# A change to a kernel

A Trainium2 kernel in raw Bass. Each change is traced through the code before it is run; then its result is given, and at the end why.

## The inputs

From the reference program:

~~~python
D_MODEL = 1024
BATCH = 1
SEQ = 512
DEPTH = 2
N_META = 16
D_FF = 4 * D_MODEL
GDN_HEADS = 4
GDN_DK = 128
GDN_DV = 128
GDN_CONV = 4
GDN_CHUNK = 64
SB_HEADS = 8
SB_DH = 64
SB_BLOCK = 128
HG_HEADS = 8
HG_DK = D_MODEL // HG_HEADS
HG_DV = D_MODEL // HG_HEADS
HG_CHUNK = 64
N_EVEN = (DEPTH + 1) // 2
N_ODD = DEPTH // 2
DN_ALPHA = float((2 * DEPTH) ** 0.25)
DN_BETA = float((8 * DEPTH) ** -0.25)
LN_EPS = 1e-5
RMS_EPS = 1e-6
L2_EPS = 1e-6
GDN_QK_W = GDN_HEADS * GDN_DK
GDN_V_W = GDN_HEADS * GDN_DV
SB_W = SB_HEADS * SB_DH
AB_SPLITS = (GDN_QK_W, GDN_QK_W, GDN_V_W, GDN_V_W, GDN_HEADS, GDN_HEADS, SB_W, SB_W, SB_W)
AB_IN = sum(AB_SPLITS)
AB_OUT_IN = GDN_V_W + SB_W
HG_K_W = HG_HEADS * HG_DK
HG_V_W = HG_HEADS * HG_DV
C_SPLITS = (HG_K_W, HG_K_W, HG_V_W, HG_V_W)
C_IN = sum(C_SPLITS)
kernel_name = "hybrid_gdn_stickbreak_hgrn2_deepnorm"
_drawn_inputs = setup_inputs
def setup_inputs(seed: int = 0) -> dict:
    key = jax.random.key(seed)
    ks = jax.random.split(key, 18)
    nrm = lambda k, shape, scale: jax.random.normal(k, shape, jnp.float32) * scale
    x = nrm(ks[0], (BATCH, SEQ, D_MODEL), 1.0)
    meta_tokens = nrm(ks[1], (N_META, D_MODEL), 1.0)
    ab_w_in = nrm(ks[2], (N_EVEN, D_MODEL, AB_IN), D_MODEL ** -0.5)
    ab_conv_w = nrm(ks[3], (N_EVEN, GDN_CONV, 2 * GDN_QK_W + GDN_V_W), GDN_CONV ** -0.5)
    ab_a_log = jnp.log(jax.random.uniform(ks[4], (N_EVEN, GDN_HEADS), jnp.float32, 1.0, 16.0))
    dt = jnp.exp(jax.random.uniform(ks[5], (N_EVEN, GDN_HEADS), jnp.float32, math.log(1e-3), math.log(1e-1)))
    ab_dt_bias = dt + jnp.log(-jnp.expm1(-dt))
    ab_gnorm_g = 1.0 + nrm(ks[6], (N_EVEN, GDN_DV), 0.02)
    ab_w_out = nrm(ks[7], (N_EVEN, AB_OUT_IN, D_MODEL), (AB_OUT_IN ** -0.5) * DN_BETA)
    c_w_in = nrm(ks[8], (N_ODD, D_MODEL, C_IN), D_MODEL ** -0.5)
    c_lb_raw = nrm(ks[9], (DEPTH, HG_K_W), 0.1)
    c_gnorm_g = 1.0 + nrm(ks[10], (N_ODD, HG_DV), 0.02)
    c_w_out = nrm(ks[11], (N_ODD, HG_V_W, D_MODEL), (HG_V_W ** -0.5) * DN_BETA)
    ln_mix_g = 1.0 + nrm(ks[12], (DEPTH, D_MODEL), 0.02)
    ln_mix_b = nrm(ks[13], (DEPTH, D_MODEL), 0.02)
    mlp_w1 = nrm(ks[14], (DEPTH, D_MODEL, D_FF), D_MODEL ** -0.5)
    mlp_w2 = nrm(ks[15], (DEPTH, D_FF, D_MODEL), (D_FF ** -0.5) * DN_BETA)
    ln_ffn_g = 1.0 + nrm(ks[16], (DEPTH, D_MODEL), 0.02)
    ln_ffn_b = nrm(ks[17], (DEPTH, D_MODEL), 0.02)
    return {"x": x, "meta_tokens": meta_tokens, "ab_w_in": ab_w_in, "ab_conv_w": ab_conv_w,
            "ab_a_log": ab_a_log, "ab_dt_bias": ab_dt_bias, "ab_gnorm_g": ab_gnorm_g, "ab_w_out": ab_w_out,
            "c_w_in": c_w_in, "c_lb_raw": c_lb_raw, "c_gnorm_g": c_gnorm_g, "c_w_out": c_w_out,
            "ln_mix_g": ln_mix_g, "ln_mix_b": ln_mix_b, "mlp_w1": mlp_w1, "mlp_w2": mlp_w2,
            "ln_ffn_g": ln_ffn_g, "ln_ffn_b": ln_ffn_b}
def setup_inputs(seed=0):
    import zlib
    import numpy as np
    out = dict(_drawn_inputs(seed))
    spreads = {}
    factors = {'meta_tokens': 3.397,
     'ab_a_log': 3.828,
     'ab_gnorm_g': 23.311,
     'c_lb_raw': 8.0,
     'c_gnorm_g': 22.654}
    for name, (base, spread) in spreads.items():
        noise = np.random.default_rng([zlib.crc32(name.encode()), seed]).standard_normal(out[name].shape)
        drawn = base * np.exp(spread * noise) if base else spread * noise
        out[name] = jnp.asarray(drawn.astype(out[name].dtype))
    for name, factor in factors.items():
        out[name] = (out[name] * factor).astype(out[name].dtype)
    return out
~~~

## The kernel

This version passes the check below. Parts that the changes do not touch are left out, as marked.

~~~python
from contextlib import ExitStack
import concourse.bass as bass
from concourse import mybir
ALU = mybir.AluOpType
ACT = mybir.ActivationFunctionType
F32 = mybir.dt.float32
F32R = mybir.dt.float32r
BF16 = mybir.dt.bfloat16
P = 128
D = 1024
KT = D // P
SEQ, N_META = 512, 16
T = SEQ + N_META
HALF = T // 2
N_FULL = T // P
TAIL = T - N_FULL * P
DEPTH = 2
GH = 4
SH, SD = 8, 64
HH = 8
COLS = 256
ALPHA = float((2 * DEPTH) ** 0.25)
LN_EPS, RMS_EPS, L2_EPS = 1e-5, 1e-6, 1e-6
EXP_LN = "natural_log_exp_and_others"
LEVELS = [1, 2, 4, 8, 16, 32, 64]
NEG = -1e30
C_GE, C_SUFFIX, C_NEG, C_LEVEL = 0, P, 2 * P, 3 * P
C_SEL = C_LEVEL + len(LEVELS) * P
C_ALL = C_SEL + GH * P
P_LNG, P_LNB = 0, 4 * KT
P_CONV = 8 * KT
P_LB = P_CONV + 12 * 4
P_GN = P_LB + 2 * HH
P_ALL = P_GN + 2
ZW = 1376
Z_PARTS = [(0, 0, 512, 0), (1, 128, 400, 512), (0, 512, 16, 912), (4, 512, 16, 928),
           (2, 256, 272, 944), (3, 384, 160, 1216)]
Z_BANKS = [(0, 0, 512), (1, 512, 432), (2, 944, 432)]
QPAD = T + 16
KH = T - P
FILLED = 3
STEPS = 2 * KT
N_CONST_LOADS = 6
PHASES = [("qkv", 6), ("z0", 2), ("qk", 4), ("v0", 2), ("out0", 4), ("mlp0", 32),
          ("f", 4), ("v1", 4), ("q1", 4), ("z1", 4), ("out1", 4), ("mlp1", 32)]
N_STAGES = sum(n for _, n in PHASES)
def _counts():
    at, stages, feature, evacs = {}, 0, 0, 1
    for name, n in PHASES:
        at[name] = (stages, feature, evacs)
        stages += n
        if name not in ("v0", "v1"):
            feature += n
            evacs += n // 2 + n // 4 if name.startswith("mlp") else n
    at["end"] = (stages, feature, evacs)
    return at
AT = _counts()
def z_where(col):
    for bank, first, n in Z_BANKS:
        if first <= col < first + n:
            return bank, col - first
def z_runs(tile, q0, q1):
    return [(c + max(s, q0) - s, max(s, q0), min(s + n, q1) - max(s, q0))
            for j, s, n, c in Z_PARTS if j == tile and max(s, q0) < min(s + n, q1)]
class Signal:
    def __init__(self, sem, per=1, step=1):
        self.sem, self.per, self.step = sem, per, step
    def at(self, i, k=None):
        k = self.per - 1 if k is None else k
        return i * (self.per * self.step) + (k + 1) * self.step
class HeadSignal:
    def __init__(self, both, a, together):
        self.sem, self.both, self.a, self.together = both.sem, both, a, together
    def at(self, i, k=None):
        per = self.both.per // 2
        k = per - 1 if k is None else k
        return self.both.at(i, self.a * per + k if self.together else 2 * k + self.a)
class HeadBuffers:
    FIRST, SECOND = 3 * T + 5 * SEQ, 5 * SEQ + P + 4
    def __init__(self, first, second):
        self.b, self.k, self.e = (first[:, x * T:(x + 1) * T] for x in range(3))
        rest = first[:, 3 * T:self.FIRST]
        self.ee, self.kt = (rest[:, x * 2 * SEQ:(x + 1) * 2 * SEQ].rearrange("p (s t) -> p s t", s=2) for x in range(2))
        self.qt = rest[:, 4 * SEQ:5 * SEQ].rearrange("p (s t) -> p s t", s=2)
        self.scores, kh_turned, states, self.kh = (second[:, x * SEQ:(x + 1) * SEQ] for x in range(4))
        self.kh_turned, self.states = (x.rearrange("p (c t) -> p c t", c=4) for x in (kh_turned, states))
        self.v = second[:, 4 * SEQ:5 * SEQ + P].rearrange("p (c t) -> p c t", c=5)
        self.decay = second[:, 5 * SEQ + P:5 * SEQ + P + 3]
def hybrid_trunk(nc, h_in, wstream, wgate, consts, hmasks, params, gate_params, out):
    ctx = ExitStack()
    with ctx:
        def levels(n):
            return [(x, x + 1) for x, m in enumerate(LEVELS[1:]) if 2 * m <= n]
        def sb(name, shape, dt=F32, c=ctx):
            return c.enter_context(nc.sbuf_tensor(name, shape, dt))
        def sig(name, per=1, step=1):
            return Signal(ctx.enter_context(nc.semaphore(name)), per, step)
        def head_sigs(name, per=1, together=False):
            both = sig(name, 2 * per)
            return [HeadSignal(both, a, together) for a in range(2)]
        PS = ctx.enter_context(nc.psum_tensor("banks", [P, 8, 512], F32))
# ... lines 102 to 110 left out
        ident = sb("ident", [P, P])
# ... lines 112 to 116 left out
        ones = sb("ones", [P, P])
        ones_d = sb("ones_d", [P, P])
        ones_h = sb("ones_h", [P, P])
        small = sb("small", [P, 4])
        eps_ln, eps_rms = small[:, 0:1], small[:, 1:2]
        gp = sb("gp", [GH, 3])
        lbt = sb("lbt", [P, 8, HH])
        lb, one_minus_lb = lbt[:, 0, :], lbt[:, 1, :]
        m0 = ExitStack()
        qkv = sb("qkv", [P, 12, T], c=m0)
        zqk = sb("zqk", [P, 3 * GH, T], c=m0)
        z0, qk = zqk[:, 0:GH, :], zqk[:, GH:3 * GH, :]
        con = sb("con", [P, C_ALL], c=m0)
        mask_in = qkv[:, 0:5, :].rearrange("p c (a t) -> p (c a) t", a=2)
        ge_mask = con[:, C_GE:C_GE + P]
        suffix = con[:, C_SUFFIX:C_SUFFIX + P]
        def level_mask(n, l):
            return con[0:n, C_LEVEL + l * P:C_LEVEL + l * P + n]
        def heads(ap, n):
            return ap.rearrange("p (o n) -> p o n", o=1).broadcast_to((n, GH, n))
        def sel_of(a):
            return con[0:GH, C_SEL + a * P:C_SEL + (a + 1) * P]
        ga = ExitStack()
        wg = sb("wg", [P, KT, 36], c=ga)
        beta = sb("beta", [GH, T], c=ga)
        gcum = sb("gcum", [GH, T], c=ga)
        colg = sb("colg", [P, N_FULL + 1, 2, GH], c=ga)
        cv = ExitStack()
        conv_in = sb("conv_in", [P, 2, T + 3], c=cv)
        conv_acc = sb("conv_acc", [P, 2, T], c=cv)
        nrm_a = sb("nrm_a", [P, 2, 2, T], c=cv)
        gtmp = sb("gtmp", [GH, 3, T], c=cv)
        cv.close()
        lp = ExitStack()
        kS, qS, vS, GB, BB, DM, MT, TT, TM, XS, AT0, KD, VB, EG, SS = (
            sb(n, [P, GH, P], c=lp) for n in ("kS", "qS", "vS", "GB", "BB", "DM", "MT", "TT", "TM", "XS", "AT0",
                                              "KD", "VB", "EG", "SS"))
        RR, VN = GB, MT
        ML = sb("ML", [P, 2, GH, P], c=lp)
        gsm = sb("gsm", [P, 6, GH], c=lp)
        gcol, bcol, gdiff, kd4, eg4, nb4 = (gsm[:, x, :] for x in range(6))
        gsel = sb("gsel", [GH, 2, P], c=lp)
        lp.close()
        ga.close()
        at = ExitStack()
        vt = sb("vt", [P, 5, SH * SD], c=at)
        sq_k = sb("sq_k", [P, 640], c=at)
        sq_q = sb("sq_q", [P, QPAD], c=at)
        sq_v = sb("sq_v", [P, 5, P], c=at)
        zs = sb("zs", [P, 2, ZW], c=at)
        sp = sb("sp", [P, 2, ZW], c=at)
        at.close()
        nb = ExitStack()
        nrm_b = sb("nrm_b", [P, 2, 2, T], c=nb)
        nb.close()
        m0.close()
        ln = ExitStack()
        rstd = sb("rstd", [P, T], c=ln)
        lnsq = sb("lnsq", [P, 2, T], c=ln)
        ln.close()
        ml = ExitStack()
        hid_hi = sb("hid_hi", [P, 16, T], F32R, c=ml)
        hid_lo = sb("hid_lo", [P, 16, T], F32R, c=ml)
        relu = sb("relu", [P, 2, T], c=ml)
# ... lines 181 to 249 left out
        r_made = sig("r_made")
        a_made = sig("a_made")
        vnew_done = sig("vnew_done")
        vnew_copied = sig("vnew_copied")
        qd_made = sig("qd_made")
        kd_made = sig("kd_made")
        o_done = sig("o_done")
        kv_done = sig("kv_done")
        o_copied = sig("o_copied")
        pair_staged = sig("pair_staged")
        z_done = sig("z_done", 2)
        softplus_made = sig("softplus_made", 2)
        z_copied = sig("z_copied", 2)
        suffix_done = sig("suffix_done", 2)
        weights_made = sig("weights_made", 2)
        values_staged = sig("values_staged")
        values_done = sig("values_done", 2)
        pair_free = sig("pair_free")
        gdn_lo_made = sig("gdn_lo_made", GH)
        level_taken = head_sigs("level_taken", 8)
        level_product = head_sigs("level_product", 7)
        diag_product = head_sigs("diag_product")
        kh_made = head_sigs("kh_made")
        kh_turned = head_sigs("kh_turned")
        kh_copied = head_sigs("kh_copied")
# ... lines 275 to 329 left out
        block = ctx.enter_context(nc.Block())
        def part(ap, m, which):
            return ap.rearrange("p (b s r) -> p b s r", s=2, r=m)[:, :, which, :]
        def halves(ap):
            return ap.rearrange("p (a t) -> p a t", a=2)
        def pair(m):
            return PS[:, 2 * m:2 * m + 2, 0:HALF]
        @block.sync
        def _(sp_):
            def load_stage(n, u):
                sp_.dma_start(w_raw[:, u, :], wstream[n]).then_inc(w_loaded[u].sem, 16)
# ... lines 341 to 353 left out
            def split_hi(n, u, first, round_):
                pool.wait_ge(w_loaded[u].sem, w_loaded[u].at(round_))
                if not first:
                    pool.wait_ge(stage_done.sem, n - 1)
                pool.sem_inc(pool_waited.sem, 1)
                pool.tensor_scalar(w_hi[:, u, :], w_raw[:, u, :], 1.0, 0.0, ALU.mult, ALU.add).then_inc(w_hi_made.sem, 1)
            def split_lo(n, u):
                pool.wait_ge(w_hi_made.sem, w_hi_made.at(n))
                pool.tensor_tensor(w_lo[:, u, :], w_raw[:, u, :], w_hi[:, u, :].bitcast(F32),
                                   ALU.subtract).then_inc(w_lo_made.sem, 1)
            def split(n, u, first, round_):
                split_hi(n, u, first, round_)
                split_lo(n, u)
            def split_rounds(a, b):
                with pool.Fori(a, b) as i:
                    for u in range(2):
                        split(i * 2 + u, u, False, i)
# ... lines 371 to 373 left out
            def mask_level(i, n, l):
                pool.wait_ge(m_made.sem, m_made.at(i))
                if l > 1:
                    pool.wait_ge(x_done.sem, x_done.at(i, l - 2))
                pool.tensor_tensor(ML[0:n, l % 2, :, 0:n], MT[0:n, :, 0:n], heads(level_mask(n, l + 1), n),
                                   ALU.mult).then_inc(level_masked.sem, 1)
# ... lines 380 to 408 left out
        def _(pe):
# ... lines 410 to 426 left out
            def x_tile(k):
                return x_hi[:, k, :], x_lo[:, k, :]
            def project(name, rounds, fresh=None):
                n0, _, e0 = AT[name]
                if fresh is not None:
                    for u in range(2):
                        stage_fm(n0 + u, u, x_tile, e0 + u, fresh=fresh if u == 0 else None)
                with pe.Fori(0 if fresh is None else 1, rounds) as i:
                    for u in range(2):
                        stage_fm(i * 2 + (n0 + u), u, x_tile, i * 2 + (e0 + u))
# ... lines 437 to 461 left out
            def head_norm_sums(r, groups, sq, weight):
                for g in range(groups):
                    pe.wait_ge(norm_squared.sem, norm_squared.at(r + g))
                    if g > 1:
                        pe.wait_ge(norm_logged.sem, norm_logged.at(r + g - 2))
                    for a in range(2):
                        for j in range(2):
                            mm = pe.matmul(PS[:, 4 * (g % 2) + 2 * a + j, 0:HALF], weight[:, :],
                                           sq[:, g % 2, a, j * HALF:(j + 1) * HALF], start=True, stop=True)
                    mm.then_inc(norm_summed.sem, 1)
                pe.wait_ge(norm_logged.sem, norm_logged.at(r + groups - 1))
# ... lines 473 to 522 left out
            def gdn_chunk(i, n, last, filled):
                n0, _, e0 = AT["z0"]
                def fill(s0, s1):
                    if not filled:
                        return
                    for step in range(s0, s1):
# ... lines 529 to 540 left out
                        if k == KT - 1:
                            mm.then_inc(tile_done[m].sem, 1)
                def each(bank, lhs, rhs, width=P, rows=n, signal=None, start=True, stop=True):
                    for a in range(GH):
                        mm = pe.matmul(PS[0:rows, bank, a * P:a * P + width], lhs(a), rhs(a), start=start, stop=stop)
                    if signal is not None:
                        mm.then_inc(signal.sem, 1)
# ... lines 548 to 609 left out
            project_tokens("v0", v_tile_done0, v_evacuated0, 1, 0)
            def scores(i, a, first=False):
                if a == 0:
                    pe.wait_ge(pair_staged.sem, pair_staged.at(i))
                if not first:
                    pe.wait_ge(logits_made.sem, logits_made.at(i - 1, a))
                rows = slice(a * SD, (a + 1) * SD)
                for j, q0, cnt, col in Z_PARTS:
                    bank, c = z_where(col)
                    diag = q0 == j * P
                    mm = pe.matmul(PS[:, 3 * a + bank, c:c + cnt], sq_k[rows, j * P:(j + 1) * P],
                                   sq_q[rows, q0:q0 + cnt], start=True, stop=not diag)
                    if diag:
                        w = min(P, cnt)
                        mm = pe.matmul(PS[:, 3 * a + bank, c:c + w], ident_b[:, :], neg_b[:, 0:w],
                                       start=False, stop=True)
                mm.then_inc(z_done.sem, 1)
            def suffix_sums(i, a):
                pe.wait_ge(softplus_made.sem, softplus_made.at(i, a))
                for j, q0, cnt, col in Z_PARTS:
                    bank, c = z_where(col)
                    later = [(r, q, m) for jj in range(j + 1, 5) for r, q, m in z_runs(jj, q0, q0 + cnt)]
                    mm = pe.matmul(PS[:, 3 * a + bank, c:c + cnt], suffix[:, :], sp[:, a, col:col + cnt],
                                   start=True, stop=not later)
                    for x, (r, q, m) in enumerate(later):
                        mm = pe.matmul(PS[:, 3 * a + bank, c + q - q0:c + q - q0 + m], ones[:, :],
                                       sp[:, a, r:r + m], start=False, stop=x == len(later) - 1)
                mm.then_inc(suffix_done.sem, 1)
            def weighted_values(i, a):
                if a == 0:
                    pe.wait_ge(pair_free.sem, pair_free.at(i))
                    pe.wait_ge(values_staged.sem, values_staged.at(i))
                pe.wait_ge(weights_made.sem, weights_made.at(i, a))
                rows = slice(a * SD, (a + 1) * SD)
                for bank, qa, qb in ((6, 0, 512), (7, 512, T)):
                    runs = [(j, r, q, m) for j in range(5) for r, q, m in z_runs(j, qa, qb)]
                    for x, (j, r, q, m) in enumerate(runs):
                        mm = pe.matmul(PS[rows, bank, q - qa:q - qa + m], sq_v[:, j, rows], sp[:, a, r:r + m],
                                       start=x == 0, stop=x == len(runs) - 1)
                mm.then_inc(values_done.sem, 1)
            scores(0, 0, True)
            scores(0, 1, True)
            with pe.Fori(0, SH // 2 - 1) as i:
                suffix_sums(i, 0)
                suffix_sums(i, 1)
                for a in range(2):
                    scores(i + 1, a)
                    weighted_values(i, a)
            for a in range(2):
                suffix_sums(SH // 2 - 1, a)
            for a in range(2):
                weighted_values(SH // 2 - 1, a)
            pe.wait_ge(pair_free.sem, pair_free.at(SH // 2))
            head_norm_sums(4, 2, nrm_b, ones_h)
            pe.wait_ge(gdn_lo_made.sem, gdn_lo_made.at(0))
            project("out0", 2)
            layer_norm_sums(0, "mlp0")
            mlp("mlp0", 0, 1)
            layer_norm_sums(1, "f")
            project("f", 2, 2)
# ... lines 670 to 675 left out
                def chunk(c):
                    return slice(N_META + c * P, N_META + (c + 1) * P)
# ... lines 678 to 727 left out
        def _(act):
            def hold():
                act.sem_inc(act_waited.sem, 1)
            def from_tile(m, n, f, dst, func):
                act.wait_ge(tile_done[m].sem, (n if m else f) + 1)
                hold()
                act.activation(halves(dst), pair(m), func).then_inc(evac[m].sem, 1)
            def evacuate(name, rounds, dst, func):
                n0, f0, _ = AT[name]
                with act.Fori(0, rounds) as i:
                    for u in range(2):
                        for m in range(2):
                            from_tile(m, i * 2 + (n0 + u), i * 2 + (f0 + u), dst[:, i * 4 + (2 * u + m), :], func)
            def evacuate_tokens(name, v_done, v_evac, rounds, dst):
                n0 = AT[name][0]
                with act.Fori(0, rounds) as i:
                    for u in range(2):
                        for j in range(5):
# ... lines 746 to 751 left out
                            act.activation(dst[0:rows, j, bass.ds(i * (2 * COLS) + u * COLS, COLS)],
                                           PS[0:rows, j, 0:COLS],
                                           ACT.Copy).then_inc(v_evac.sem, 1)
            def head_norms(r, groups, src, buf):
                for g in range(groups + 1):
                    if g < groups:
# ... lines 758 to 761 left out
                    if g:
# ... lines 763 to 766 left out
                        act.wait_ge(norm_logged.sem, norm_logged.at(r + g - 1))
                        act.activation(buf[:, b, :, :], buf[:, b, :, :], ACT.Exp, scale=-0.5).then_inc(norm_scaled.sem, 1)
            def layer_norm(r):
                for k in range(KT):
# ... lines 771 to 776 left out
                act.wait_ge(ln_logged.sem, ln_logged.at(r))
                act.activation(rstd[:, :], rstd[:, :], ACT.Exp, scale=-0.5).then_inc(ln_rstd_made.sem, 1)
                for k in range(KT):
                    act.wait_ge(ln_scaled.sem, ln_scaled.at(r, k))
                    col = P_LNB + r * KT + k
                    dst, done = (x_hi, x_hi_made) if r < 3 else (h, out_ready)
                    act.activation(dst[:, k, :], h[:, k, :], ACT.Identity, bias=par[:, col:col + 1]).then_inc(done.sem, 1)
            def mlp(name, r):
                n0, f0, _ = AT[name]
                for hf in range(2):
                    with act.Fori(0, 4) as i:
                        for u in range(2):
                            for m in range(2):
                                t = i * 4 + (2 * u + m)
                                from_tile(m, i * 2 + (n0 + 16 * hf + u), i * 2 + (f0 + 16 * hf + u), relu[:, m, :], ACT.Relu)
                                act.wait_ge(hidden_squared.sem, hidden_squared.at(r * 2 + hf, t))
                                hold()
                                act.activation(hid_hi[:, t, :], sqr[:, m, :],
                                               ACT.Copy).then_inc(hidden_hi_made.sem, 1)
            for dst, src in ((con[:], consts[:, P:]), (ident[:], consts[:, 0:P]), (mask_in, hmasks),
                             (par[:], params), (gp[:, 0:2], gate_params)):
                act.dma_start(dst, src).then_inc(consts_loaded.sem, 16)
            act.wait_ge(wg_cleared.sem, wg_cleared.at(0))
            act.dma_start(wg[:, :, 0:GH], wgate[0]).then_inc(wgate_loaded.sem, 16)
            act.dma_start(wg[:, :, 32:32 + GH], wgate[1]).then_inc(wgate_loaded.sem, 16)
            act.wait_ge(consts_loaded.sem, consts_loaded.at(N_CONST_LOADS - 1))
            for k in range(KT):
                act.activation(x_hi[:, k, :], h[:, k, :], ACT.Copy).then_inc(x_hi_made.sem, 1)
            act.wait_ge(consts_made.sem, consts_made.at(0))
            n0, f0, _ = AT["qkv"]
            with act.Fori(0, 3) as i:
                for u in range(2):
# ... lines 809 to 815 left out
            act.preload_act_table_set(EXP_LN)
            act.activation(gp[:, 2:3], gp[:, 0:1], ACT.Exp).then_inc(rate_made.sem, 1)
            act.activation(lbt[:, 6, :], lbt[:, 3, :], ACT.Exp)
            act.activation(lbt[:, 7, :], lbt[:, 4, :], ACT.Exp).then_inc(lb_exp.sem, 1)
            act.wait_ge(decay_logit_made.sem, decay_logit_made.at(0))
            act.activation(gtmp[:, 1, :], gtmp[:, 0, :], ACT.Abs).then_inc(gate_soft.sem, 1)
            act.wait_ge(gate_soft.sem, gate_soft.at(0, 0))
            act.activation(gtmp[:, 1, :], gtmp[:, 1, :], ACT.Exp, scale=-1.0).then_inc(gate_soft.sem, 1)
            act.wait_ge(gate_soft.sem, gate_soft.at(0, 1))
            act.activation(gtmp[:, 1, :], gtmp[:, 1, :], ACT.Ln, bias=small[0:GH, 2:3]).then_inc(gate_soft.sem, 1)
# ... lines 826 to 833 left out
            def gdn_chunk(i, n, last, filled):
                n0, f0, _ = AT["z0"]
                def take_tile(half):
                    if filled:
                        u, m = half // 2, half % 2
                        from_tile(m, i * 2 + (n0 + u), i * 2 + (f0 + u), zqk[:, i * 4 + half, :], ACT.Copy)
# ... lines 840 to 846 left out
                rows = PS[:, 4, :].rearrange("p (h t) -> p h t", h=GH)[:, :, 0:n]
                act.activation(GB[:, :, 0:n], rows, ACT.Copy).then_inc(gb_made.sem, 1)
                act.wait_ge(state_ready.sem, state_ready.at(i))
                act.activation(EG[:, :, 0:n], rows, ACT.Exp).then_inc(eg_made.sem, 1)
                act.wait_ge(beta_rows_done.sem, beta_rows_done.at(i))
                rows = PS[:, 5, :].rearrange("p (h t) -> p h t", h=GH)[:, :, 0:n]
                act.activation(BB[:, :, 0:n], rows, ACT.Copy).then_inc(bb_made.sem, 1)
                act.wait_ge(gdiff_made.sem, gdiff_made.at(i))
                act.activation(kd4[0:n], gdiff[0:n], ACT.Exp, scale=-1.0)
                act.activation(eg4[0:n], gcol[0:n], ACT.Exp).then_inc(col_decay_made.sem, 1)
                act.wait_ge(dm_exponent.sem, dm_exponent.at(i))
                act.activation(DM[0:n, :, 0:n], DM[0:n, :, 0:n], ACT.Exp).then_inc(dm_exp.sem, 1)
                act.wait_ge(t_turned.sem, t_turned.at(i))
                bank = [PS[0:n, b, :].rearrange("p (h t) -> p h t", h=GH) for b in range(8)]
                act.activation(TM[0:n, :, 0:n], bank[6][:, :, 0:n], ACT.Copy).then_inc(t_first.sem, 1)
                for l, _ in levels(n):
                    act.wait_ge(x_done.sem, x_done.at(i, l))
                    act.activation(XS[0:n, :, 0:n], bank[7][:, :, 0:n], ACT.Copy).then_inc(x_copied.sem, 1)
                    if l % 2:
                        take_tile(l // 2)
                act.wait_ge(vnew_done.sem, vnew_done.at(i))
                act.activation(VN[0:n, :, :], bank[7], ACT.Copy).then_inc(vnew_copied.sem, 1)
                act.wait_ge(o_done.sem, o_done.at(i))
                o = PS[:, 4, :].rearrange("p (h t) -> p h t", h=GH)[:, :, 0:n]
# ... lines 871 to 874 left out
                gdn_chunk(i, P, False, True)
            gdn_chunk(FILLED, P, False, False)
            gdn_chunk(N_FULL, TAIL, True, False)
            act.activation(z0, z0, ACT.Silu)
            act.wait_ge(pads_cleared.sem, pads_cleared.at(0))
            evacuate_tokens("v0", v_tile_done0, v_evacuated0, 1, vt)
            act.preload_act_table_set(EXP_LN)
            def stage_pair(i):
                act.activation(sq_k[:, 0:T], qk[:, i + GH, :], ACT.Copy)
                act.activation(sq_q[:, 0:T], qk[:, i, :], ACT.Copy).then_inc(pair_staged.sem, 1)
            def stage_values(i):
                act.activation(sq_v[:, :, :], vt[:, :, bass.ds(i * P, P)], ACT.Copy).then_inc(values_staged.sem, 1)
            def softplus(i, a, first=False):
                act.wait_ge(z_copied.sem, z_copied.at(i, a))
                if not first:
                    act.wait_ge(values_done.sem, values_done.at(i - 1, a))
                act.activation(sp[:, a, :], zs[:, a, :], ACT.Abs).then_inc(z_abs.sem, 1)
                act.wait_ge(z_abs.sem, z_abs.at(i, a))
                act.activation(sp[:, a, :], sp[:, a, :], ACT.Exp, scale=-1.0).then_inc(z_exp.sem, 1)
                act.wait_ge(z_exp.sem, z_exp.at(i, a))
                act.activation(sp[:, a, :], sp[:, a, :], ACT.Ln, bias=small[:, 2:3]).then_inc(z_log.sem, 1)
            def weights(i, a):
                act.wait_ge(logits_made.sem, logits_made.at(i, a))
                act.activation(sp[:, a, :], zs[:, a, :], ACT.Exp).then_inc(weights_made.sem, 1)
            def pair_out(i):
                act.wait_ge(values_done.sem, values_done.at(i))
                hold()
                act.activation(x_hi[:, i + GH, 0:512], PS[:, 6, :], ACT.Copy)
                act.activation(x_hi[:, i + GH, 512:T], PS[:, 7, 0:TAIL], ACT.Copy).then_inc(pair_hi_made.sem, 1)
            stage_pair(0)
            stage_values(0)
            softplus(0, 0, True)
            softplus(0, 1, True)
            with act.Fori(0, SH // 2 - 1) as i:
                stage_pair(i + 1)
                weights(i, 0)
                weights(i, 1)
                softplus(i + 1, 0)
                softplus(i + 1, 1)
                pair_out(i)
                stage_values(i + 1)
            weights(SH // 2 - 1, 0)
            weights(SH // 2 - 1, 1)
            pair_out(SH // 2 - 1)
            def gate(g0, src, tiles, hi_made):
                for a in range(tiles):
                    act.wait_ge(norm_gated.sem, norm_gated.at(g0 + a // 2))
                    act.activation(x_hi[:, a, :], src[:, a, :], ACT.Copy).then_inc(hi_made.sem, 1)
            act.wait_ge(o_copied.sem, o_copied.at(N_FULL))
            head_norms(4, 2, qkv[:, 0:GH, :], nrm_b)
# ... lines 925 to 936 left out
            with act.Fori(0, HH // 2) as i:
# ... lines 938 to 944 left out
                for a, hb in enumerate(head_sets):
                    act.wait_ge(b_made[a].sem, b_made[a].at(i))
                    act.activation(hb.e, hb.b, ACT.Exp).then_inc(eb_made[a].sem, 1)
                for l in range(len(LEVELS)):
                    for a, hb in enumerate(head_sets):
                        act.wait_ge(level_exponent[a].sem, level_exponent[a].at(i, l))
                        act.activation(hb.ee[:, l % 2, :], hb.ee[:, l % 2, :], ACT.Exp).then_inc(level_exp[a].sem, 1)
                    if l == 0:
                        for a, hb in enumerate(head_sets):
                            act.wait_ge(kh_exponent[a].sem, kh_exponent[a].at(i))
                            act.activation(hb.kh[:, 0:KH], hb.kh[:, 0:KH], ACT.Exp, scale=-1.0).then_inc(kh_exp[a].sem, 1)
                    if l == 1:
                        for a, hb in enumerate(head_sets):
# ... lines 958 to 976 left out
        def _(dve):
            def hold():
                dve.sem_inc(dve_waited.sem, 1)
            def head_norms(r, groups, src, buf, scale):
                for g in range(groups):
                    x = src[:, 2 * g:2 * g + 2, :]
                    dve.wait_ge(norm_scaled.sem, norm_scaled.at(r + g))
                    dve.scalar_tensor_tensor(x, x, scale(g), buf[:, g % 2, :, :], ALU.mult,
                                             ALU.mult).then_inc(norm_applied.sem, 1)
            def gate(r, g0, groups, src, buf, z, gain, hi_made, lo_made):
                for g in range(groups + 1):
                    if g < groups:
# ... lines 989 to 1000 left out
            def add_residual(m, n, f, tile, scale):
                dve.wait_ge(tile_done[m].sem, (n if m else f) + 1)
                hold()
                dve.scalar_tensor_tensor(halves(h[:, tile, :]), halves(h[:, tile, :]), scale, pair(m),
                                         ALU.mult, ALU.add).then_inc(evac[m].sem, 1)
            def clear_sum():
                dve.memset(ln_sum[:, :], 0.0).then_inc(ln_partial.sem, 1)
            def add_to_sum(r, m, evacuated, tile):
                dve.wait_ge(evac[m].sem, evacuated)
                dve.wait_ge(ln_partial.sem, ln_partial.at(r, tile))
                hold()
                dve.tensor_tensor(ln_sum[:, :], ln_sum[:, :], h[:, tile, :], ALU.add).then_inc(ln_partial.sem, 1)
            def out_projection(name, r):
                n0, f0, e0 = AT[name]
                clear_sum()
                with dve.Fori(0, 2) as i:
                    for u in range(2):
                        for m in range(2):
                            add_residual(m, i * 2 + (n0 + u), i * 2 + (f0 + u), i * 4 + (2 * u + m), ALPHA)
                            add_to_sum(r, m, i * 2 + (e0 + u + 1), i * 4 + (2 * u + m))
# ... lines 1021 to 1083 left out
            L = [lbt[:, x, :] for x in range(8)]
# ... lines 1085 to 1120 left out
            for c in range(N_FULL + 1):
                n = min(P, T - c * P)
                dve.tensor_tensor_scan(gcum[:, c * P:c * P + n], ones[0:GH, 0:n], gtmp[:, 0, c * P:c * P + n], 0.0,
                                       ALU.mult, ALU.add).then_inc(gcum_made.sem, 1)
            head_norms(0, 4, qkv, nrm_a, lambda g: P ** -0.5 if g < 2 else 1.0)
            dve.wait_ge(norm_applied.sem, norm_applied.at(3))
            dve.memset(SS[:, :, :], 0.0).then_inc(state_ready.sem, 1)
            def gdn_chunk(i, n, last, filled):
# ... lines 1129 to 1140 left out
                dve.wait_ge(dm_made.sem, dm_made.at(i))
                dve.tensor_tensor(MT[0:n, :, 0:n], bank[6][:, :, 0:n], DM[0:n, :, 0:n], ALU.mult).then_inc(m_made.sem, 1)
                dve.wait_ge(m_made.sem, m_made.at(i, 0))
                dve.wait_ge(bb_made.sem, bb_made.at(i))
# ... lines 1145 to 1147 left out
                dve.wait_ge(m_first.sem, m_first.at(i))
                dve.tensor_tensor(TT[0:n, :, 0:n], heads(ident[0:n, 0:n], n), XS[0:n, :, 0:n], ALU.subtract).then_inc(tt_first.sem, 1)
                dve.wait_ge(qk_done.sem, qk_done.at(i))
                dve.tensor_tensor(AT0[0:n, :, 0:n], bank[7][:, :, 0:n], DM[0:n, :, 0:n], ALU.mult).then_inc(a_made.sem, 1)
                dve.wait_ge(col_decay_made.sem, col_decay_made.at(i))
                dve.wait_ge(k_turned.sem, k_turned.at(i))
# ... lines 1154 to 1163 left out
                for l, _ in lv:
                    if l < len(lv) - 1:
# ... lines 1166 to 1168 left out
                        else:
                            dve.wait_ge(t_updated.sem, t_updated.at(i, l - 1))
                        dve.tensor_tensor(TM[0:n, :, 0:n], TM[0:n, :, 0:n], bank[4][:, :, 0:n], ALU.subtract).then_inc(t_updated.sem, 1)
                    dve.wait_ge(p2_done.sem, p2_done.at(i, l))
                    if l == 0:
                        dve.wait_ge(tt_first.sem, tt_first.at(i))
                    else:
                        dve.wait_ge(tt_updated.sem, tt_updated.at(i, l - 1))
                    dve.tensor_tensor(TT[0:n, :, 0:n], TT[0:n, :, 0:n], bank[5][:, :, 0:n], ALU.subtract).then_inc(tt_updated.sem, 1)
                dve.wait_ge(ks_done.sem, ks_done.at(i))
                dve.wait_ge(vb_made.sem, vb_made.at(i))
# ... lines 1180 to 1198 left out
            tail = [r.rearrange("p (b t) -> p b t", b=2) for r in (zs[:, 0, 512:ZW], zs[:, 1, 512:ZW])]
            def copy_scores(i, a, first=False):
                dve.wait_ge(z_done.sem, z_done.at(i, a))
                if not first:
                    dve.wait_ge(weights_made.sem, weights_made.at(i - 1, a))
                dve.tensor_scalar(zs[:, a, 0:512], PS[:, 3 * a, :], SD ** -0.5, None, ALU.mult)
                dve.tensor_scalar(tail[a], PS[:, 3 * a + 1:3 * a + 3, 0:432], SD ** -0.5, None,
                                  ALU.mult).then_inc(z_copied.sem, 1)
            def softplus(i, a):
                dve.wait_ge(z_log.sem, z_log.at(i, a))
                dve.wait_ge(z_copied.sem, z_copied.at(i, a))
                dve.scalar_tensor_tensor(sp[:, a, :], zs[:, a, :], 0.0, sp[:, a, :], ALU.max,
                                         ALU.add).then_inc(softplus_made.sem, 1)
            def logits(i, a):
                dve.wait_ge(suffix_done.sem, suffix_done.at(i, a))
                dve.tensor_tensor(zs[:, a, 0:512], zs[:, a, 0:512], PS[:, 3 * a, :], ALU.subtract)
                dve.tensor_tensor(tail[a], tail[a], PS[:, 3 * a + 1:3 * a + 3, 0:432],
                                  ALU.subtract).then_inc(logits_made.sem, 1)
            def pair_out(i):
                dve.wait_ge(pair_hi_made.sem, pair_hi_made.at(i))
                hold()
                dve.tensor_tensor(x_lo[:, i + GH, 0:512], PS[:, 6, :], x_hi[:, i + GH, 0:512].bitcast(F32), ALU.subtract)
                dve.tensor_tensor(x_lo[:, i + GH, 512:T], PS[:, 7, 0:TAIL], x_hi[:, i + GH, 512:T].bitcast(F32),
                                  ALU.subtract).then_inc(pair_free.sem, 1)
            for a in range(2):
                copy_scores(0, a, True)
            for a in range(2):
                softplus(0, a)
            with dve.Fori(0, SH // 2 - 1) as i:
                logits(i, 0)
                logits(i, 1)
                copy_scores(i + 1, 0)
                copy_scores(i + 1, 1)
                softplus(i + 1, 0)
                softplus(i + 1, 1)
                pair_out(i)
            logits(SH // 2 - 1, 0)
            logits(SH // 2 - 1, 1)
            pair_out(SH // 2 - 1)
            gate(4, 0, 2, qkv, nrm_b, z0, par[:, P_GN:P_GN + 1], gdn_hi_made, gdn_lo_made)
            out_projection("out0", 0)
            layer_norm(0, "mlp0")
            mlp("mlp0", 0)
            layer_norm(1, "f")
            L = [lbt[:, x, :] for x in range(8)]
            dve.wait_ge(lb_exp.sem, lb_exp.at(0))
            steps = [(L[5], L[6], L[7], ALU.add), None, (L[6], L[6], L[5], ALU.mult), (L[7], L[7], L[5], ALU.mult),
                     (L[7], L[6], L[7], ALU.add), (L[0], L[7], L[6], ALU.subtract), None]
# ... lines 1247 to 1256 left out
            with dve.Fori(0, 2) as i:
                for u in range(2):
                    for m in range(2):
# ... lines 1260 to 1262 left out
                        dve.tensor_scalar(fg[:, t, :], fg[:, t, :], lbt[:, 1, bass.ds(t, 1)], lbt[:, 0, bass.ds(t, 1)],
                                          ALU.mult, ALU.add).then_inc(f_made.sem, 1)
            dve.wait_ge(f_made.sem, f_made.at(HH - 1))
            for m in range(2):
# ... lines 1267 to 1271 left out
            with dve.Fori(0, HH // 2) as i:
                def take(a, hb, l):
                    m = LEVELS[l]
                    def blocks(ap):
                        return ap.rearrange("p (b r) -> p b r", r=m)
                    dve.wait_ge(level_product[a].sem, level_product[a].at(i, l))
                    dve.wait_ge(level_taken[a].sem, level_taken[a].at(i, l))
                    hold()
                    dve.copy_predicated(part(hb.scores, m, 1), blocks(hmask[:, l, 0:SEQ // 2]),
                                        blocks(PS[:, 2 * a + l % 2, 0:SEQ // 2])).then_inc(level_taken[a].sem, 1)
                for a, hb in enumerate(head_sets):
                    dve.wait_ge(logf_made[a].sem, logf_made[a].at(i))
                    for c in range(N_FULL + 1):
                        t0, t1 = (N_META + (c - 1) * P, N_META + c * P) if c else (0, N_META)
                        dve.tensor_tensor_scan(hb.b[:, t0:t1], ones[:, 0:t1 - t0], hb.e[:, t0:t1], 0.0,
                                               ALU.mult, ALU.add).then_inc(b_made[a].sem, 1)
                    dve.tensor_scalar(hb.k, fg[:, i * 2 + a, :], -1.0, 1.0, ALU.mult, ALU.add).then_inc(k_made[a].sem, 1)
                for a, hb in enumerate(head_sets):
                    dve.wait_ge(b_made[a].sem, b_made[a].at(i))
# ... lines 1291 to 1302 left out
                for l, m in enumerate(LEVELS):
                    for a, hb in enumerate(head_sets):
# ... lines 1305 to 1312 left out
                        dve.tensor_tensor(hb.qt[:, l % 2, :].rearrange("p (b r) -> p b r", r=m),
                                          part(q1[:, i * 2 + a, N_META:T], m, 1),
                                          part(hb.ee[:, l % 2, :], m, 1), ALU.mult).then_inc(level_scaled[a].sem, 1)
                    for a, hb in enumerate(head_sets):
                        if l == 0:
# ... lines 1318 to 1339 left out
def _columns(a):
    return a.reshape(-1, P).T
def kernel(x, meta_tokens, ab_w_in, ab_conv_w, ab_a_log, ab_dt_bias, ab_gnorm_g, ab_w_out, c_w_in, c_lb_raw,
# ... lines 1343 to 1348 left out
    def stages(w):
        k, n = w.shape
        return w.reshape(k // D, KT, P, n // COLS, COLS).transpose(3, 0, 2, 1, 4).reshape(-1, P, KT * COLS)
    def mlp(l):
        for half in range(2):
            yield stages(mlp_w1[l][:, half * 2048:(half + 1) * 2048])
            yield stages(mlp_w2[l][half * 2048:(half + 1) * 2048])
# ... lines 1356 to 1366 left out
    consts = np.concatenate([np.asarray(t, np.float32) for t in tables], 1)
    hmasks = np.zeros((P, 10, HALF), np.float32)
# ... lines 1369 to 1382 left out
    args = [nc.dram_tensor(k, v.shape, mybir.dt.from_np(v.dtype), kind="ExternalInput").ap() for k, v in arrays.items()]
    out = nc.dram_tensor("out", (KT, P, SEQ), F32, kind="ExternalOutput").ap()
# ... lines 1385 to 1389 left out
~~~

## The check

Each version is built for the chip and then run in the instruction-level simulator with its race detector on. The run must end, and the outputs must be finite and agree with the reference within bounds. A version can fail by a data race, a semaphore race, a deadlock, NaN or inf, wrong values, a read of memory that it has not written, or a refusal by the build. The simulator fills memory that was never written with NaN and refuses most reads of bytes that still belong to an earlier tile. The race detector takes semaphore waits and drains, with what follows from them, as order. Queue order serves between TensorE's matmuls and transposes, except in the row-tile case below; on another engine it does not order a compute instruction's write after an earlier compute instruction's read, whatever the distance. It also counts as data races, when nothing orders them, two engines on one PSUM bank and 32-partition quadrant, reads included; two matmuls from different row tiles of one tiling mode into one bank and quadrant; and two Pool instructions in which different Q7 cores both read or both write the same 16 partitions, the cores being counted from each operand's start partition. A wait on an engine's compute instruction covers its earlier compute instructions. Most reads of SBUF or PSUM bytes last written under another tensor's name are refused, padding included.

## Change 1, to the kernel above

~~~diff
--- before.py
+++ after.py
@@ -24,9 +24,9 @@
 EXP_LN = "natural_log_exp_and_others"
 LEVELS = [1, 2, 4, 8, 16, 32, 64]
 NEG = -1e30
-C_GE, C_SUFFIX, C_NEG, C_LEVEL = 0, P, 2 * P, 3 * P
-C_SEL = C_LEVEL + len(LEVELS) * P
-C_ALL = C_SEL + GH * P
+C_GE, C_SUFFIX, C_NEG, C_SHARED = 0, P, 2 * P, 3 * P
+C_LEVEL, C_SEL = 0, len(LEVELS) * P
+C_GDN = C_SEL + GH * P
 P_LNG, P_LNB = 0, 4 * KT
 P_CONV = 8 * KT
 P_LB = P_CONV + 12 * 4
@@ -35,12 +35,13 @@
 ZW = 1376
 Z_PARTS = [(0, 0, 512, 0), (1, 128, 400, 512), (0, 512, 16, 912), (4, 512, 16, 928),
            (2, 256, 272, 944), (3, 384, 160, 1216)]
+Z_LAST = 928
 Z_BANKS = [(0, 0, 512), (1, 512, 432), (2, 944, 432)]
 QPAD = T + 16
 KH = T - P
 FILLED = 3
 STEPS = 2 * KT
-N_CONST_LOADS = 6
+N_CONST_LOADS = 7
 PHASES = [("qkv", 6), ("z0", 2), ("qk", 4), ("v0", 2), ("out0", 4), ("mlp0", 32),
           ("f", 4), ("v1", 4), ("q1", 4), ("z1", 4), ("out1", 4), ("mlp1", 32)]
 N_STAGES = sum(n for _, n in PHASES)
@@ -59,6 +60,7 @@
     for bank, first, n in Z_BANKS:
         if first <= col < first + n:
             return bank, col - first
+LATER = {3: (384, ZW - 160), 2: (256, ZW - 160 - 272), 1: (128, ZW - 160 - 272 - 400)}
 def z_runs(tile, q0, q1):
     return [(c + max(s, q0) - s, max(s, q0), min(s + n, q1) - max(s, q0))
             for j, s, n, c in Z_PARTS if j == tile and max(s, q0) < min(s + n, q1)]
@@ -126,17 +128,18 @@
         qkv = sb("qkv", [P, 12, T], c=m0)
         zqk = sb("zqk", [P, 3 * GH, T], c=m0)
         z0, qk = zqk[:, 0:GH, :], zqk[:, GH:3 * GH, :]
-        con = sb("con", [P, C_ALL], c=m0)
+        con = sb("con", [P, C_SHARED], c=m0)
         mask_in = qkv[:, 0:5, :].rearrange("p c (a t) -> p (c a) t", a=2)
         ge_mask = con[:, C_GE:C_GE + P]
         suffix = con[:, C_SUFFIX:C_SUFFIX + P]
         def level_mask(n, l):
-            return con[0:n, C_LEVEL + l * P:C_LEVEL + l * P + n]
+            return gdn_con[0:n, C_LEVEL + l * P:C_LEVEL + l * P + n]
         def heads(ap, n):
             return ap.rearrange("p (o n) -> p o n", o=1).broadcast_to((n, GH, n))
         def sel_of(a):
-            return con[0:GH, C_SEL + a * P:C_SEL + (a + 1) * P]
+            return gdn_con[0:GH, C_SEL + a * P:C_SEL + (a + 1) * P]
         ga = ExitStack()
+        gdn_con = sb("gdn_con", [P, C_GDN], c=ga)
         wg = sb("wg", [P, KT, 36], c=ga)
         beta = sb("beta", [GH, T], c=ga)
         gcum = sb("gcum", [GH, T], c=ga)
@@ -165,6 +168,7 @@
         sq_v = sb("sq_v", [P, 5, P], c=at)
         zs = sb("zs", [P, 2, ZW], c=at)
         sp = sb("sp", [P, 2, ZW], c=at)
+        wt = sb("wt", [P, 2, ZW], c=at)
         at.close()
         nb = ExitStack()
         nrm_b = sb("nrm_b", [P, 2, 2, T], c=nb)
@@ -259,6 +263,7 @@
         pair_staged = sig("pair_staged")
         z_done = sig("z_done", 2)
         softplus_made = sig("softplus_made", 2)
+        later_summed = sig("later_summed", 6)
         z_copied = sig("z_copied", 2)
         suffix_done = sig("suffix_done", 2)
         weights_made = sig("weights_made", 2)
@@ -626,14 +631,21 @@
                 mm.then_inc(z_done.sem, 1)
             def suffix_sums(i, a):
                 pe.wait_ge(softplus_made.sem, softplus_made.at(i, a))
-                for j, q0, cnt, col in Z_PARTS:
+                for j, q0, cnt, col in sorted(Z_PARTS, key=lambda part: -part[0]):
                     bank, c = z_where(col)
-                    later = [(r, q, m) for jj in range(j + 1, 5) for r, q, m in z_runs(jj, q0, q0 + cnt)]
+                    q, end = max(q0, (j + 1) * P), min(q0 + cnt, T)
+                    later = q < end
                     mm = pe.matmul(PS[:, 3 * a + bank, c:c + cnt], suffix[:, :], sp[:, a, col:col + cnt],
                                    start=True, stop=not later)
-                    for x, (r, q, m) in enumerate(later):
-                        mm = pe.matmul(PS[:, 3 * a + bank, c + q - q0:c + q - q0 + m], ones[:, :],
-                                       sp[:, a, r:r + m], start=False, stop=x == len(later) - 1)
+                    if later and j == 3:
+                        mm = pe.matmul(PS[:, 3 * a + bank, c + q - q0:c + end - q0], ones[:, :],
+                                       sp[:, a, Z_LAST:Z_LAST + end - q], start=False, stop=True)
+                    elif later:
+                        first, at = LATER[j + 1]
+                        if q0 == j * P:
+                            pe.wait_ge(later_summed.sem, later_summed.at(i, 3 * a + 2 - j))
+                        mm = pe.matmul(PS[:, 3 * a + bank, c + q - q0:c + end - q0], ones[:, :],
+                                       wt[:, a, at + q - first:at + end - first], start=False, stop=True)
                 mm.then_inc(suffix_done.sem, 1)
             def weighted_values(i, a):
                 if a == 0:
@@ -644,7 +656,7 @@
                 for bank, qa, qb in ((6, 0, 512), (7, 512, T)):
                     runs = [(j, r, q, m) for j in range(5) for r, q, m in z_runs(j, qa, qb)]
                     for x, (j, r, q, m) in enumerate(runs):
-                        mm = pe.matmul(PS[rows, bank, q - qa:q - qa + m], sq_v[:, j, rows], sp[:, a, r:r + m],
+                        mm = pe.matmul(PS[rows, bank, q - qa:q - qa + m], sq_v[:, j, rows], wt[:, a, r:r + m],
                                        start=x == 0, stop=x == len(runs) - 1)
                 mm.then_inc(values_done.sem, 1)
             scores(0, 0, True)
@@ -652,9 +664,10 @@
             with pe.Fori(0, SH // 2 - 1) as i:
                 suffix_sums(i, 0)
                 suffix_sums(i, 1)
-                for a in range(2):
-                    scores(i + 1, a)
-                    weighted_values(i, a)
+                scores(i + 1, 0)
+                scores(i + 1, 1)
+                weighted_values(i, 0)
+                weighted_values(i, 1)
             for a in range(2):
                 suffix_sums(SH // 2 - 1, a)
             for a in range(2):
@@ -793,7 +806,7 @@
                                 hold()
                                 act.activation(hid_hi[:, t, :], sqr[:, m, :],
                                                ACT.Copy).then_inc(hidden_hi_made.sem, 1)
-            for dst, src in ((con[:], consts[:, P:]), (ident[:], consts[:, 0:P]), (mask_in, hmasks),
+            for dst, src in ((con[:], consts[:, P:P + C_SHARED]), (gdn_con[:], consts[:, P + C_SHARED:]), (ident[:], consts[:, 0:P]), (mask_in, hmasks),
                              (par[:], params), (gp[:, 0:2], gate_params)):
                 act.dma_start(dst, src).then_inc(consts_loaded.sem, 16)
             act.wait_ge(wg_cleared.sem, wg_cleared.at(0))
@@ -884,10 +897,8 @@
                 act.activation(sq_q[:, 0:T], qk[:, i, :], ACT.Copy).then_inc(pair_staged.sem, 1)
             def stage_values(i):
                 act.activation(sq_v[:, :, :], vt[:, :, bass.ds(i * P, P)], ACT.Copy).then_inc(values_staged.sem, 1)
-            def softplus(i, a, first=False):
+            def softplus(i, a):
                 act.wait_ge(z_copied.sem, z_copied.at(i, a))
-                if not first:
-                    act.wait_ge(values_done.sem, values_done.at(i - 1, a))
                 act.activation(sp[:, a, :], zs[:, a, :], ACT.Abs).then_inc(z_abs.sem, 1)
                 act.wait_ge(z_abs.sem, z_abs.at(i, a))
                 act.activation(sp[:, a, :], sp[:, a, :], ACT.Exp, scale=-1.0).then_inc(z_exp.sem, 1)
@@ -895,7 +906,7 @@
                 act.activation(sp[:, a, :], sp[:, a, :], ACT.Ln, bias=small[:, 2:3]).then_inc(z_log.sem, 1)
             def weights(i, a):
                 act.wait_ge(logits_made.sem, logits_made.at(i, a))
-                act.activation(sp[:, a, :], zs[:, a, :], ACT.Exp).then_inc(weights_made.sem, 1)
+                act.activation(wt[:, a, :], zs[:, a, :], ACT.Exp).then_inc(weights_made.sem, 1)
             def pair_out(i):
                 act.wait_ge(values_done.sem, values_done.at(i))
                 hold()
@@ -903,8 +914,8 @@
                 act.activation(x_hi[:, i + GH, 512:T], PS[:, 7, 0:TAIL], ACT.Copy).then_inc(pair_hi_made.sem, 1)
             stage_pair(0)
             stage_values(0)
-            softplus(0, 0, True)
-            softplus(0, 1, True)
+            softplus(0, 0)
+            softplus(0, 1)
             with act.Fori(0, SH // 2 - 1) as i:
                 stage_pair(i + 1)
                 weights(i, 0)
@@ -1209,6 +1220,21 @@
                 dve.wait_ge(z_copied.sem, z_copied.at(i, a))
                 dve.scalar_tensor_tensor(sp[:, a, :], zs[:, a, :], 0.0, sp[:, a, :], ALU.max,
                                          ALU.add).then_inc(softplus_made.sem, 1)
+            def sum_later(i, a, first=False):
+                dve.wait_ge(softplus_made.sem, softplus_made.at(i, a))
+                if not first:
+                    dve.wait_ge(values_done.sem, values_done.at(i - 1, a))
+                own = {j: col for j, q0, _, col in Z_PARTS if q0 == j * P}
+                for j in (3, 2, 1):
+                    col, at, n = own[j], LATER[j][1], T - (j + 1) * P
+                    if j == 3:
+                        src = sp[:, a, Z_LAST:Z_LAST + n]
+                    else:
+                        src = wt[:, a, LATER[j + 1][1]:LATER[j + 1][1] + n]
+                        dve.wait_ge(later_summed.sem, later_summed.at(i, 3 * a + 2 - j))
+                    dve.tensor_copy(wt[:, a, at:at + P], sp[:, a, col:col + P])
+                    dve.tensor_tensor(wt[:, a, at + P:at + P + n], sp[:, a, col + P:col + P + n], src,
+                                      ALU.add).then_inc(later_summed.sem, 1)
             def logits(i, a):
                 dve.wait_ge(suffix_done.sem, suffix_done.at(i, a))
                 dve.tensor_tensor(zs[:, a, 0:512], zs[:, a, 0:512], PS[:, 3 * a, :], ALU.subtract)
@@ -1224,13 +1250,16 @@
                 copy_scores(0, a, True)
             for a in range(2):
                 softplus(0, a)
+                sum_later(0, a, True)
             with dve.Fori(0, SH // 2 - 1) as i:
                 logits(i, 0)
                 logits(i, 1)
                 copy_scores(i + 1, 0)
                 copy_scores(i + 1, 1)
                 softplus(i + 1, 0)
+                sum_later(i + 1, 0)
                 softplus(i + 1, 1)
+                sum_later(i + 1, 1)
                 pair_out(i)
             logits(SH // 2 - 1, 0)
             logits(SH // 2 - 1, 1)
~~~

### Trace

1. The hunks, in order.
 - Constants: `con` is cut to `C_SHARED` = 384 columns. `C_LEVEL`, `C_SEL` = 0, 896 and `C_GDN` = 1408 are re-based on a new `gdn_con`.
 - `Z_LAST` = 928; `N_CONST_LOADS` 6 to 7; `LATER` is added.
 - `gdn_con` is placed first in scope `ga`; `wt` [P,2,1376] last in scope `at`.
 - New semaphore `later_summed`, per 6.
 - PE: `suffix_sums` is reordered and reads `wt`; `weighted_values` reads `wt`; both `scores` now precede both `weighted_values`.
 - ACT: a split DMA, `softplus` loses its `values_done` wait, `weights` writes `wt`.
 - DVE: new `sum_later`, called after each `softplus`.

2. Constants. The old `con` took `consts[:, P:]`, with levels at 384 and selectors at 1280. Now `consts[:, P:P + C_SHARED]` fills `con`, and the rest, 1408 columns, fills `gdn_con` with levels at 0 and selectors at 896, so the same columns are read. `C_GE`, `C_SUFFIX`, `C_NEG` stay below 384. The ACT list held five loads against a count of 6, so one is issued elsewhere; six plus one is 7. `gdn_con` is only named inside functions called after it exists.

3. Layout in bytes per partition, from the end of `zqk`.
 - Old: `con` 7168, then `ga` 5536 and `lp` 35936, ending at 48640; `at` ended at 46720.
 - New: `con` 1536, `ga` 11168, `lp` 35936, again 48640; `at` is 39552 + 11008 = 50560, ending at 52096.
 - The peak of this scope grows by 3456. The full total cannot be formed: lines 102 to 116 and 181 to 249 are left out. Whether the later HGRN2 scope, with `fg`, `q1` and others, sets the overall peak cannot be told from the printed lines.

4. `LATER` by numbers: 3 → (384, 1216), 2 → (256, 944), 1 → (128, 544). Part 1 sits at column 512 in `sp`, so is 544 a slip? `wt` holds sums here, addressed only through `LATER`: tile 1 needs 528 − 128 = 400 columns, 544 to 944; tile 2 needs 272, 944 to 1216; tile 3 needs 144, 1216 to 1360. They are disjoint and abut, so 544 is consistent.

5. `sum_later` run for each j.
 - j=3: n=16; copies `sp[1216:1344]` to `wt[1216:1344]`, then `wt[1344:1360]` = `sp[1344:1360]` + `sp[928:944]`, which is tile 4 at queries 512 to 528.
 - j=2: n=144; copy to 944..1072, then 1072..1216 = `sp[1072:1216]` + `wt[1216:1360]`.
 - j=1: n=272; copy to 544..672, then 672..944 = `sp[640:912]` + `wt[944:1216]`; `sp[512:912]` is part 1 exactly.
 - Each is the sum over tiles j and above. Reads and writes of one call do not overlap except through waits: j=2 waits `later_summed.at(i, 3a)`, j=1 waits `3a+1`. The increment sits on the add, and a wait on it covers the earlier copy.

6. `suffix_sums`, order 4, 3, 2, 1, then the two parts of 0.
 - j=4: q=640 against end 528, no second matmul. j=3: `sp[928:944]` onto queries 512..528.
 - j=2: `wt[1216:1360]` onto 384..528, waits k=3a. j=1: `wt[944:1216]`, waits 3a+1.
 - j=0, q0=0: `wt[544:928]` onto 128..512, waits 3a+2. j=0, q0=512: `wt[928:944]`, with no wait of its own, but it follows the part that waited.
 - The result equals the old loop over later tiles, with the ones matmul summing partitions.
 - Bank 1 holds parts 4, 1 and 0b, bank 2 parts 3 and 2. Does a `start=True` spoil a neighbour? The Trainium skill says `first_mm` clears written bits over the whole bank and not data. Each group ends before the next start in its bank, so finished sums stand.

7. Semaphore values. Each pair i gives six increments, a=0 first: values 1..3 and 4..6 at i=0, 19..24 at i=3. One engine increments, in order. The DVE prologue serves i=0 and the loop i=1..3, matching PE's loop and tail.

8. The wait removed from ACT `softplus`. Formerly `sp` held the weights until `weighted_values` read them; now `wt` does. Readers of `sp[:, a]` at i on other engines are DVE `softplus`, `sum_later(i,a)` and PE `suffix_sums(i,a)`. The Abs at i+1 waits `z_copied.at(i+1, a)`, which DVE raises after `sum_later(i)` and after `logits(i,a)`, itself behind `suffix_done.at(i, a)`. All these reads are covered.

9. Hazards on `wt`.
 - `weights(i,a)` overwrites the sums: `logits_made` follows `suffix_done`, so PE's reads are over, and DVE's own reads come earlier on DVE.
 - `sum_later(i+1,a)` overwrites the weights: it waits `values_done.at(i, a)`, and PE had waited `weights_made`. DVE's writes after its own reads of pair i are also ordered that way, since PE waited the last `later_summed` of that pair.
 - `weights` fills all 1376 columns before `weighted_values` reads.

10. Cycle check, loop trip i. PE: `scores(i+1,0)` needs `logits(i,0)`, `scores(i+1,1)` needs `logits(i,1)`; DVE issues both at its head. `weighted_values(i,a)` needs `weights_made(i,a)`, which ACT issues before `softplus(i+1)`, plus `pair_free.at(i)` and `values_staged.at(i)` from trip i−1 (for i=0 the first `pair_free` increment is in a left-out line, unchanged). DVE then blocks in `sum_later(i+1,0)` on `values_done(i,0)`, which needs nothing further from DVE. `sum_later(i+1,1)` likewise. `pair_out(i)` comes last on both engines. The last trip hands i=3 to the tails, so no cycle forms.

11. Row tiles. The two `scores` now run back to back from row tiles 0 and 64, but into banks 0–2 and 3–5. The two `weighted_values` share banks 6 and 7 in different quadrants, as the tail already had them.

12. Shifted overlaps. `vt` now lies over `gdn_con`, `wg`, `beta` and part of `gcum`; the pads lie over `beta`, `gcum`, `kS` and `qS` where they lay over `qS`, `vS`, RR (=`GB`) and `BB`. The code that raises `pads_cleared` is left out. Its place formerly held RR, a late GDN buffer, so an early clear would already have collided; this is inference. `wt` lies over `SS`, `ML`, `gsm`, `gsel`. Its first write follows `z_done(0,a)` from PE and `z_log(0,a)` from ACT. Nothing printed leaves an old access unordered.

13. Operands: the new DVE instructions are fp32 in SBUF from partition 0, with both inputs in one quadrant. The names `at` and `first` are local to their functions.

14. Weighing. No fault appears on the printed lines. The riskiest new access is the sum written over the previous weights in `wt`, closed by `dve.wait_ge(values_done.sem, values_done.at(i - 1, a))`. What remains open is unseen: the total space and the pad clearing. The forecast is a pass.

Verdict before the run: it passes the check (chance of passing: 82 in 100).

### Result

The version passed the check.

## Why change 1 passed

A near version read memory that it had not written, or went out of bounds:

~~~text
RuntimeError: Attempt to read data for sbuf tensor wt (id: 60) accessed memory that's potentially conflicting with
  - ML (line 97, 
~~~

From that version to this one:

~~~diff
--- before.py
+++ after.py
@@ -634,5 +634,5 @@
                 for j, q0, cnt, col in sorted(Z_PARTS, key=lambda part: -part[0]):
                     bank, c = z_where(col)
-                    q, end = max(q0, (j + 1) * P), q0 + cnt
+                    q, end = max(q0, (j + 1) * P), min(q0 + cnt, T)
                     later = q < end
                     mm = pe.matmul(PS[:, 3 * a + bank, c:c + cnt], suffix[:, :], sp[:, a, col:col + cnt],
@@ -1225,12 +1225,11 @@
                 if not first:
                     dve.wait_ge(values_done.sem, values_done.at(i - 1, a))
-                own = {j: (q0, cnt, col) for j, q0, cnt, col in Z_PARTS if q0 == j * P and j}
+                own = {j: col for j, q0, _, col in Z_PARTS if q0 == j * P}
                 for j in (3, 2, 1):
-                    q0, cnt, col = own[j]
-                    at = LATER[j][1]
+                    col, at, n = own[j], LATER[j][1], T - (j + 1) * P
                     if j == 3:
-                        n, src = T - 4 * P, sp[:, a, Z_LAST:Z_LAST + T - 4 * P]
+                        src = sp[:, a, Z_LAST:Z_LAST + n]
                     else:
-                        n, src = own[j + 1][1], wt[:, a, LATER[j + 1][1]:LATER[j + 1][1] + own[j + 1][1]]
+                        src = wt[:, a, LATER[j + 1][1]:LATER[j + 1][1] + n]
                         dve.wait_ge(later_summed.sem, later_summed.at(i, 3 * a + 2 - j))
                     dve.tensor_copy(wt[:, a, at:at + P], sp[:, a, col:col + P])
~~~

The change breaks most easily at the padded part of tile 3. `Z_PARTS` gives it 160 columns, (3, 384, 160, 1216), ending at query 544, while T is 528. The sums in `wt` cover only 144 of these columns, 1216 to 1360. The deciding line is `col, at, n = own[j], LATER[j][1], T - (j + 1) * P`. At j=3 `n` is 16: the copy fills 1216..1344 and the add 1344..1360. At j=2 it is 144, so the source is `wt[1216:1360]`, exactly what j=3 wrote.

The near version took the source length from `own[j + 1][1]`, 160 at j=2. It read `wt[1216:1376]`, whose last 16 columns no instruction had yet written. By the printed shapes `wt` starts 41088 bytes after `zqk`, so for a=0 those columns are bytes 46528 to 46592. They fall inside `ML`, 43424 to 47520, the tensor the message names. For a=1 they lie past all of `lp`. The message names no instruction; the reader is likely this DVE add at a=0. The refusal of bytes written under another name is the check's rule.

The same length also made j=2 write 1072..1232, over tile 3's first 16 sums. The consequence of that was not run.

On a chip. No chip run of this version is shown, and a pass in the simulator leaves that open.

The trace in hindsight. Steps 4 and 5 decided it: "Tile 3 needs 144, 1216 to 1360" and the source `wt[1216:1360]` are right, and they close the read on which the near version failed. The trace did not remark that part 3 is padded to 160, and step 14 named another access as riskiest.

Step 12 is false where it says "`wt` lies over `SS`, `ML`, `gsm`, `gsel`". `EG` occupies 39328 to 41376 and `wt` starts at 41088, so its first 288 bytes also lie over `EG`. Step 10 is false where it says "`pair_out(i)` comes last on both engines": on ACT `stage_values(i + 1)` follows it, but that call contains no wait, so no cycle comes of it.

Step 3's remark on the peak and step 12's on the pad clearing rested on left-out lines and inference. The pass settles that the build found room and that no race was reported on the pads in the simulator.

To carry over. When running sums are stored under a layout whose parts are padded, compare each read length with the columns the previous step really wrote; a part's printed width may include padding that the sums never fill.
